# A change to a kernel

A Trainium2 kernel in raw Bass. Each change is traced through the code before it is run; then its result is given, and at the end why.

## The inputs

From the reference program:

~~~python
D_MODEL = 1024
BATCH = 1
SEQ = 512
DEPTH = 2
HEAD_DIM = 64
A_WIDTH = D_MODEL // 2
A_HEADS = A_WIDTH // HEAD_DIM
CHUNK = 128
B_WIDTH = D_MODEL // 2
CONV_WIDTH = 31
IN_WIDTH = 2 * A_WIDTH + 2 * B_WIDTH
ATTN_HEADS = D_MODEL // HEAD_DIM
DILATED_PATTERNS = ((128, 1), (512, 4), (2048, 16))
BLOCK = 128
ROPE_THETA = 10000.0
D_FF = 2816
FFN_CONV_WIDTH = 3
EPS = 1e-6
NEG = -1e30
NSA_Q_HEADS = 6
NSA_KV_HEADS = 2
NSA_HPG = NSA_Q_HEADS // NSA_KV_HEADS
NSA_WIDTH = NSA_Q_HEADS * HEAD_DIM
N_BRANCH = 3
NSA_KV_COLS = N_BRANCH * 2 * NSA_KV_HEADS * HEAD_DIM
CMP_BLOCK = 32
CMP_STRIDE = 16
CMP_HIDDEN = 64
SEL_BLOCK = 64
SEL_TOP_N = 16
WINDOW = 512
FORCE_SCORE = 1.0e4
GLA_HEADS = 6
GLA_DK = 32
GLA_DV = 64
GLA_WIDTH = GLA_HEADS * GLA_DV
GLA_GATE_RANK = 16
GLA_GATE_NORM = 16.0
GLA_CHUNK = 64
POOL_WINDOWS = (2, 4, 8, 16)
POOL_GROUPS = 4
POOL_GROUP = 64
POOL_WIDTH = POOL_GROUPS * POOL_GROUP
MIX_WIDTH = NSA_WIDTH + GLA_WIDTH + POOL_WIDTH
D_FF_2 = 4 * D_MODEL
def setup_inputs(seed=0):
    out = dict(first_inputs(seed))
    for name, value in second_inputs(seed + 1).items():
        if name != "x":
            out[name + "_2"] = value
    return out
def setup_inputs(seed=0):
    import zlib
    import numpy as np
    out = dict(_drawn_inputs(seed))
    spreads = {}
    factors = {'even_norm_g': 2.928,
     'even_b_in': 2.966,
     'even_v_ln_g': 8.0,
     'even_v_ln_b': 8.0,
     'even_b_s': 5.792,
     'even_conv_ln_g': 4.707,
     'even_conv_ln_b': 5.315,
     'odd_norm_g': 8.0,
     'ffn_norm_g': 2.909,
     'ffn_conv_b': 2.888,
     'cmp_pos_2': 22.687,
     'gla_b_gate_2': 8.0,
     'gla_norm_g_2': 23.32,
     'pool_scale_2': 22.406,
     'cmp_w1_2': 2.687}
    for name, (base, spread) in spreads.items():
        noise = np.random.default_rng([zlib.crc32(name.encode()), seed]).standard_normal(out[name].shape)
        drawn = base * np.exp(spread * noise) if base else spread * noise
        out[name] = jnp.asarray(drawn.astype(out[name].dtype))
    for name, factor in factors.items():
        out[name] = (out[name] * factor).astype(out[name].dtype)
    return out
~~~

## The kernel

This version passes the check below. Parts that the changes do not touch are left out, as marked.

~~~python
from contextlib import ExitStack
import numpy as np
import concourse.bass as bass
from concourse import mybir
F32 = mybir.dt.float32
F32R = mybir.dt.float32r
I32 = mybir.dt.int32
ALU = mybir.AluOpType
ACT = mybir.ActivationFunctionType
AX = mybir.AxisListType
P = 128
T = 512
TT = T // P
D = 1024
DC = D // P
# ... lines 16 to 22 left out
FF = 2816
FC = FF // P
FF2 = 4096
F2C = FF2 // P
F2H = F2C // 2
HD = 64
PAIRS = D // P
# ... lines 30 to 32 left out
GLA_CHUNK = 64
GLA_CHUNKS = T // GLA_CHUNK
DEPTH2 = 2
# ... lines 36 to 44 left out
Z_TILES = 22
RANK = 16
GLA_DK, GLA_DV = 32, 64
GK = 3 * GLA_DK
POOL_PAD = 16
GATE_ROW = 32
SWAPS = ((Z_KC, 7), (Z_KS, 2), (Z_Q[0], 2), (Z_Q[1], 2), (Z_Q[2], 3), (Z_KW, 7))
E_IN = 0
E_OUT = E_IN + 16
F_UP = [E_OUT + DC, 0]
F_DOWN = [F_UP[0] + 2 * FC, 0]
O_QKV = F_DOWN[0] + FC
O_OUT = O_QKV + 3 * PAIRS
F_UP[1] = O_OUT + DC
F_DOWN[1] = F_UP[1] + 2 * FC
L_IN = [F_DOWN[1] + FC, 0]
L_SLOTS = Z_TILES + DC + 2 * F2C
L_IN[1] = L_IN[0] + L_SLOTS
# ... lines 63 to 85 left out
    TAB_COLS += _w
TAB_EVEN = TAB_AT["swap2"][0]
ROW_BYTES = 2048
# ... lines 89 to 94 stand in the diff
ADD = {n: 2 * HC + 1 + i for i, n in enumerate(LAYER_NORMS)}
ORDER = (2, 3, 4, 5, 6, 7, 0, 1)
CENT = {n: 2 * HC + DC * i for i, n in enumerate(LAYER_NORMS)}
# ... lines 98 to 103 stand in the diff
    NORM[_n] = (_at, _i)
    _at += _w
ROWS, _at = {}, 0
for _n, _w in [("v", HC), ("conv", HC), ("final", DC)] + [(f"ln{a}_{l}", DC) for l in range(DEPTH2) for a in (1, 2)]:
    ROWS[_n] = _at
    _at += _w
H_FILL = {n: DC * i for i, n in enumerate(
    ["even", "even_out", "f0", "odd", "f1"] + [f"{a}{l}" for l in range(DEPTH2) for a in ("in", "out", "up")])}
XR = {n: DC * i for i, n in enumerate(
# ... lines 113 to 115 left out
def make_tables():
# ... lines 117 to 122 left out
    half, half2 = HD // 2, 8
    for base in (0, HD):
# ... lines 125 to 149 left out
    last = CMP_STRIDE * np.arange(N_CMP)[None, None, :] + CMP_BLOCK - 1
    t["cmp_mask"] = np.where(last <= token, 0.0, BIG).reshape(P, TT * N_CMP)
    count, window = np.zeros((P, 2, POOL_PAD)), np.zeros((P, 2))
    for g, w in enumerate((2, 4, 8, 16)):
        rows = slice(HD * (g % 2), HD * (g % 2) + HD)
# ... lines 155 to 159 left out
def program(nc, wstream, xt, vecs, tables, spatial_w, spatial_b, gate_w, pool_w, cmp_w1, cmp_w2, cmp_p, out):
    with ExitStack() as ctx:
        def sb(name, shape, dt=F32, scope=ctx):
            return scope.enter_context(nc.sbuf_tensor(name, shape, dt))
        def sem(name):
            return ctx.enter_context(nc.semaphore(name))
        PS = ctx.enter_context(nc.psum_tensor("PS", [P, 8, T], F32))
        TAB = sb("TAB", [P, TAB_COLS])
        sb("FILL", [P, TAB_FILL])
        X = sb("X", [P, DC, T])
        HH = sb("HH", [P, DC, T], F32R)
        HL = sb("HL", [P, DC, T], F32R)
        RAW = sb("RAW", [P, 2, D])
        WH = sb("WH", [P, 2, D], F32R)
        WL = sb("WL", [P, 2, D], F32R)
# ... lines 175 to 179 left out
        COL = sb("COL", [P, 4 * TT])
        def vec(name, j=0):
            return VEC[:, VEC_AT[name] + j:VEC_AT[name] + j + 1]
# ... lines 183 to 188 stand in the diff
            CONV = sb("CONV", [P, HC, T], scope=even)
            SIG = sb("SIG", [P, T], scope=even)
            U = sb("U", [P, HC, T], scope=even)
# ... lines 192 to 197 left out
            ZE = sb("ZE", [P, 2, T], scope=even)
            RSTDV = sb("RSTDV", [P, T], scope=even)
# ... lines 200 to 208 stand in the diff
        ZF = NBF[:, 4:6, :]
        with ExitStack() as odd:
            sb("FILLO", [P, SCOPE_FILL], scope=odd)
            NBO = sb("NBO", [P, DC, T], scope=odd)
            COSR, SINR = NBO[:, 0, :], NBO[:, 1, :]
            OH = sb("OH", [P, PAIRS, T], F32R, scope=odd)
            OL = sb("OL", [P, PAIRS, T], F32R, scope=odd)
# ... lines 216 to 277 left out
        with ExitStack() as ffn2:
# ... lines 279 to 282 left out
            MH2 = sb("MH2", [P, F2H, T], F32R, scope=ffn2)
            ML2 = sb("ML2", [P, F2H, T], F32R, scope=ffn2)
        w_loaded = [sem("w_loaded0"), sem("w_loaded1")]
        w_hi = sem("w_hi")
        w_lo = sem("w_lo")
        tile_done = sem("tile_done")
# ... lines 289 to 293 left out
        y_done = sem("y_done")
        x_ready = sem("x_ready")
        h_hi = sem("h_hi")
        h_lo = sem("h_lo")
# ... lines 298 to 326 left out
        f_mlo = sem("f_mlo")
# ... lines 328 to 402 left out
        q_lo = sem("q_lo")
# ... lines 404 to 410 left out
        def _(sp):
            def load_x(n):
                w = DC // X_PARTS
                sp.dma_start(X[:, n * w:(n + 1) * w, :], xt[:, n * w:(n + 1) * w, :]).then_inc(x_loaded[n], 16)
            sp.dma_start(RAW[:, 0, :], wstream[0:P, :]).then_inc(w_loaded[0], 16)
# ... lines 416 to 420 left out
            sp.dma_start(RAW[:, 1, :], wstream[P:2 * P, :]).then_inc(w_loaded[1], 16)
# ... lines 422 to 425 left out
            with sp.Fori(1, SLOTS // 2) as i:
                for b in range(2):
                    sp.wait_ge(w_lo, 2 * i + b - 1)
                    sp.dma_start(RAW[:, b, :], wstream[bass.ds((2 * i + b) * P, P), :]).then_inc(w_loaded[b], 16)
            for n in range(DC):
                sp.wait_ge(x_new, DC * (2 * DEPTH2 - 1) + n + 1)
                sp.dma_start(out[:, n, :], X[:, n, :]).then_inc(out_stored, 16)
            sp.wait_ge(out_stored, 16 * DC)
        @block.gpsimd
        def _(pool):
            pool.memset(CB[:, :, 0:PAD], 0.0).then_inc(e_pad, 1)
            pool.wait_ge(s_loaded, 32)
            pool.affine_select(out=WS[:], in_=WS[:], pattern=[[0, 2 * HC], [1, P]], base=0, channel_multiplier=-1,
# ... lines 439 to 445 stand in the diff
                pool.memset(AT[:], 0.0).then_inc(m_zero, 1)
                for n in range(2):
                    pool.wait_ge(z_kept, Z_TILES * l + Z_PU[n] + 1)
# ... lines 449 to 451 left out
                    for dst in (PA, PD) if n == 0 else (PA, PD, PA, PD):
                        first = 2 * width - 1
# ... lines 454 to 456 left out
                    for half, win in ((0, PA), (1, PD)):
                        rows = slice(half * HD, (half + 1) * HD)
                        early = tab("inv_count")[rows, n * POOL_PAD:(n + 1) * POOL_PAD]
# ... lines 460 to 467 left out
                        last = pool.tensor_tensor(u[:, 2 * POOL_PAD:], win[rows, 2 * POOL_PAD:], u[:, 2 * POOL_PAD:],
                                                  ALU.subtract)
                    last.then_inc(p_sum, 1)
        @block.scalar
        def _(act):
            def split_hi(i, c, first=False):
                b = c % 2
                act.wait_ge(w_loaded[b], 16 * (i + c // 2 + 1))
# ... lines 476 to 481 stand in the diff
                    act.activation(buf[:, n, :], src[:, n, :], ACT.Square).then_inc(n_sq, 1)
            def bring_root(nm):
                n = NORM[nm][1]
                act.activation(WARM[:, n:n + 1], tab("ones")[:, 0:1], ACT.Sqrt)
            def root(nm, bank, width):
                n = NORM[nm][1]
                eps = tab("eps")[:, 1:2] if nm.startswith("ln") else tab("eps")[:, 0:1]
                act.wait_ge(n_sum, n + 1)
                if nm == "conv":
                    act.activation(STD[:], PS[:, bank, :], ACT.Sqrt, scale=1.0 / width, bias=eps).then_inc(n_std, 1)
                else:
                    act.activation(COL[:, COL_STD:COL_STD + TT], PS[:, bank, 0:TT], ACT.Sqrt, scale=1.0 / width, bias=eps)\
                       .then_inc(n_std, 1)
            def rows_hi(buf, base):
                for n in range(DC):
                    act.wait_ge(n_row, base + n + 1)
                    act.activation(HH[:, n, :], buf[:, n, :], ACT.Copy).then_inc(h_hi, 1)
# ... lines 499 to 509 stand in the diff
            split_hi(0, 1, first=True)
            root("even", 2, D)
            for j in range(HC):
                split_hi(0, 2 * j + 2)
                split_hi(0, 2 * j + 3)
# ... lines 515 to 524 left out
            def y_high(n):
                act.wait_ge(e_y, n + 1)
                act.activation(HH[:, n, :], Y[:, n, :], ACT.Copy).then_inc(h_hi, 1)
# ... lines 528 to 548 left out
            for t in range(TT):
                act.wait_ge(e_vt, t + 1)
                act.activation(VTOK[:, t, :], PS[:, 2 + t, :], ACT.Copy).then_inc(e_vtok, 1)
# ... lines 552 to 559 left out
            root("conv", 7, HALF)
            y_high(2)
            y_high(3)
            for n in range(HC):
                if n % 2 == 0:
                    split_hi(0, E_OUT + 2 + n // 2)
                act.wait_ge(n_row, ROWS["conv"] + n + 1)
                act.activation(Y[:, HC + n, :], NB[:, n, :], ACT.Silu, scale=vec("even_conv_ln_g", n),
# ... lines 568 to 581 stand in the diff
                    if b == 0 and not first:
                        act.wait_ge(f_silu, FC * l + i)
                    w = VEC[:, bass.ds(VEC_AT[cv] + 8 * i + 4 * b, 4)]
                    act.wait_ge(f_z, 2 * FC * l + 2 * i + b + 1)
                    act.activation(ACCS[:, b, :], ZF[:, b, :], ACT.Identity, scale=w[:, 2:3], bias=w[:, 3:4]).then_inc(f_acc, 1)
                def gate(i):
                    act.wait_ge(f_conv, 2 * FC * l + 2 * i + 1)
                    act.activation(SG[:], ACCS[:, 0, :], ACT.Silu).then_inc(f_silu, 1)
                def high(i):
                    act.wait_ge(f_mid, FC * l + i + 1)
                    act.activation(MH[:, bass.ds(i, 1), :], MID[:], ACT.Copy).then_inc(f_mhi, 1)
# ... lines 593 to 597 left out
                with act.Fori(1, FC) as i:
                    split_hi(base + i, 2)
                    last_tap(i, 0)
                    high(i - 1)
                    split_hi(base + i, 3)
                    last_tap(i, 1)
                    gate(i)
                high(FC - 1)
                down = F_DOWN[l] // 2
# ... lines 607 to 613 stand in the diff
                    for e in range(2):
                        w = (i + 1) * P
                        act.wait_ge(at_max, 8 * u + 2 * q + e + 1)
# ... lines 617 to 619 left out
            def keep_pt(u, PT=PT):
                for e in range(2):
                    act.wait_ge(at_pt, 2 * u + e + 1)
                    act.activation(PT[:, e, :], head_banks(e)[:, 0:1280], ACT.Copy).then_inc(at_ptc, 1)
            bring_root("odd")
            fill_scaled(NBO, "odd_norm_g", new_x("odd"))
            def raw(dst, side, scale, m, c, b):
                act.wait_ge(tile_done, O_QKV + 6 * m + c + 1)
# ... lines 628 to 636 left out
            def keep_vt(j, b):
                act.wait_ge(o_turn, j + 1)
                act.activation(VT[:], PS[:, b, :].rearrange("p (a b) -> p a b", a=TT), ACT.Copy).then_inc(o_vt, 1)
# ... lines 640 to 652 left out
            def heads_out(j):
                act.wait_ge(at_o, j + 1)
                act.activation(OH[:, bass.ds(j, 1), :], PS[:, 2, :], ACT.Copy).then_inc(o_hi, 1)
# ... lines 656 to 664 left out
            def pair_step(m, r):
# ... lines 666 to 676 left out
                split_hi(base + 3 * m, c + 3)
                high_q(j + 1)
            with act.Fori(0, PAIRS // 2 - 1) as m:
                for r in range(2):
                    pair_step(m, r)
            pair_step(PAIRS // 2 - 1, 0)
            exps(PAIRS - 1)
# ... lines 684 to 696 stand in the diff
                squares(NB2, X, range(DC), n_cent, CENT[nm])
                root(nm, 2, D)
                bias = nm.replace("_", "_b")
                for n in range(DC):
                    act.wait_ge(n_row, ROWS[nm] + n + 1)
                    if fill is not None:
                        act.activation(HH[:, n, :], NB2[:, n, :], ACT.Identity, bias=vec(bias, n)).then_inc(h_hi, 1)
                    act.activation(X[:, n, :], NB2[:, n, :], ACT.Identity, bias=vec(bias, n)).then_inc(x_new, 1)
            def mix_layer(l):
                z0 = L_IN[l]
# ... lines 707 to 727 left out
                def hi(s):
                    split_hi(0, z0 + s)
                def take(s):
                    act.wait_ge(tile_done, z0 + s + 1)
# ... lines 732 to 772 left out
                def keep_compressed():
                    act.wait_ge(c_kv, l + 1)
                    act.activation(KCS[:], PS[:, 5, 0:N_CMP], ACT.Copy)
                    act.activation(VCS[:], PS[0:N_CMP, 6, 0:P], ACT.Copy).then_inc(c_kept, 1)
# ... lines 777 to 779 left out
                def cmp_keep(jj):
                    act.wait_ge(c_t, NSA_PAIRS * l + jj + 1)
                    act.activation(PTC, PS[0:N_CMP, 5:7, :], ACT.Copy).then_inc(c_ptc, 1)
# ... lines 783 to 786 left out
                def keep_gla_keys():
# ... lines 788 to 790 left out
                    act.activation(view[:, 1, :], PS[:, 7, 0:4 * GK], ACT.Copy).then_inc(g_ktok, 1)
# ... lines 792 to 807 left out
                def mix_high(c):
# ... lines 809 to 816 left out
                    act.activation(HH[:, c, :], mixed(c), ACT.Copy).then_inc(h_hi, 1)
# ... lines 818 to 896 left out
                hi(23)
                mix_high(4)
                act.wait_ge(z_kept, Z_TILES * (l + 1))
                for n in range(3):
                    og = ZT[:, Z_OG + n, :]
                    ins = act.activation(og, og, ACT.Silu)
# ... lines 903 to 910 stand in the diff
                    done = F2C * l + F2H * half
                    with act.Fori(0, F2H // 2) as i:
                        for b in range(2):
                            act.wait_ge(tile_done, up + 2 * i + b + 1)
                            act.activation(RB[:, b, :], PS[:, b, :], ACT.Relu).then_inc(q_relu, 1)
# ... lines 916 to 925 stand in the diff
                square_ffn(l)
                layer_norm(f"ln2_{l}", None if l == DEPTH2 - 1 else H_FILL[f"in{l + 1}"])
        @block.tensor
        def _(pe):
            def project(i, c, bank=None, beside=None):
                b = c % 2
                bank = b if bank is None else bank
                pe.wait_ge(w_lo, 2 * i + c + 1)
                for k in range(DC):
# ... lines 935 to 940 left out
                    if k == DC - 1:
                        last.then_inc(tile_done, 1)
            def add_rows(i, c, rh, rl, first, final, frees=None, order=ORDER):
                b = c % 2
                pe.wait_ge(w_lo, 2 * i + c + 1)
                for n in order if first else range(DC):
                    if frees and n in frees:
                        pe.wait_ge(*frees[n])
                    w = slice(n * P, (n + 1) * P)
                    pe.matmul(PS[:, n, :], WH[:, b, w], rh, start=first, stop=False)
                    pe.matmul(PS[:, n, :], WH[:, b, w], rl, start=False, stop=False)
                    last = pe.matmul(PS[:, n, :], WL[:, b, w], rh, start=False, stop=final)
# ... lines 953 to 958 stand in the diff
                    pe.matmul(PS[:, bank, :], tab("ones"), buf[:, n, :], start=(q == 0), stop=(q == len(waits) - 1))\
                      .then_inc(done, 1)
            def sum_tokens(buf, n, bank, final):
                for t in range(TT):
                    last = pe.matmul(PS[:, bank, t:t + 1], buf[:, n, t * P:(t + 1) * P], tab("ones")[:, 0:1],
                                     start=(n == 0 and t == 0), stop=(final and t == TT - 1))
                return last
            def widen(nm, col, bank):
                pe.wait_ge(n_col, WIDE[nm])
# ... lines 968 to 971 left out
            def sum_squares(buf, n, bank, nm, final):
                pe.wait_ge(n_sq, NORM[nm][0] + n + 1)
                if nm == "conv":
                    last = pe.matmul(PS[:, bank, :], tab("ones"), buf[:, n, :], start=(n == 0), stop=final)
                else:
# ... lines 977 to 982 stand in the diff
                for step in range(DC + behind):
                    for b in range(tiles):
                        k = step - b * behind
# ... lines 986 to 996 stand in the diff
                        sum_squares(buf, step - behind, 2, nm, step == DC + 1)
            pe.wait_ge(c_loaded, 32)
            first_tiles(0, H_FILL["even"], 1, NB, "even")
            def tile(s, beside=None):
                if s >= 2:
                    pe.wait_ge(e_z, s - 1)
                project(0, s, beside=beside)
# ... lines 1004 to 1037 left out
                                         VTOK[:, t, h * HD:(h + 1) * HD], WS[:, h, :], start=True, stop=True)
                last.then_inc(e_mix, 1)
            sum_rows(CONV, 6, [(0, e_conv, 2 * TAPS), (1, e_conv, 2 * TAPS), (3, e_kept3, 1), (2, e_conv, 3 * TAPS)], n_add)
# ... lines 1041 to 1053 stand in the diff
                        pe.wait_ge(f_z, 2 * FC * l + 2 * i + b - 1)
                        project(base + i, b)
                down = F_DOWN[l] // 2
                done = 2 * FC * (l + 1)
                for b in range(2):
                    pe.wait_ge(f_mlo, FC * l + b + 1)
                    add_rows(down, b, MH[:, b, :], ML[:, b, :], b == 0, False,
                             {0: (f_z, done - 1), 1: (f_z, done)} if b == 0 else None)
                with pe.Fori(1, FC // 2 - 1) as i:
                    for b in range(2):
# ... lines 1064 to 1073 stand in the diff
                    w = (i + 1) * P
                    for e in range(2):
                        bank = 2 + 3 * e + ROW_AT[i] // T
                        if i and bank in frees:
                            pe.wait_ge(*frees[bank])
                        short(head_banks(e)[:, ROW_AT[i]:ROW_AT[i] + w], e, slice(i * P, w), slice(0, w), i > 0)
# ... lines 1080 to 1135 left out
            with pe.Fori(0, PAIRS // 2 - 1) as m:
# ... lines 1137 to 1139 left out
            turn_p(PAIRS - 1)
            values(PAIRS - 1, VT)
            for k in range(DC):
# ... lines 1143 to 1158 stand in the diff
                    sum_squares(NB2, n, 2, nm, n == DC - 1)
                widen(nm, COL_RSTD, 3)
            def mix_layer(l):
                z0 = L_IN[l]
                def tile(s):
                    if s == Z_OG:
                        kept(s - 1)
                    elif s == Z_OG + 1:
# ... lines 1167 to 1170 left out
                def kept(s):
                    pe.wait_ge(z_kept, Z_TILES * l + s + 1)
# ... lines 1173 to 1195 left out
                def hidden(kv):
                    pe.wait_ge(c_tb, 2 * l + kv + 1)
                    for t in range(CMP_BLOCK):
                        for g in range(2):
                            rows = slice(g * HD, (g + 1) * HD)
# ... lines 1201 to 1215 left out
                def cmp_scores(jj):
                    pe.wait_ge(c_kept, l + 1)
                    pe.wait_ge(r_done, 6 * l + 3 + jj)
                    for i in range(TT):
                        for e in range(2):
                            rows = slice(e * HD, (e + 1) * HD)
# ... lines 1222 to 1268 left out
                def chunk_states():
                    pe.wait_ge(g_ktok, l + 1)
                    pe.wait_ge(g_vtok, l + 1)
                    for a in range(2):
                        for c in range(GLA_CHUNKS - 1):
                            rows = slice((c % 2) * GLA_CHUNK, (c % 2 + 1) * GLA_CHUNK)
# ... lines 1275 to 1282 left out
                def within(n):
# ... lines 1284 to 1287 left out
                    for t in range(TT):
                        cols = slice(t * P, (t + 1) * P)
                        for e in range(2):
                            a, h = divmod(2 * n + e, 3)
                            rows = slice(h * GLA_DK, (h + 1) * GLA_DK)
# ... lines 1293 to 1295 left out
                def gla_values(n):
# ... lines 1297 to 1305 left out
                    for c in range(1, GLA_CHUNKS):
                        cols = slice(c * GLA_CHUNK, (c + 1) * GLA_CHUNK)
                        for e in range(2):
                            a, h = divmod(2 * n + e, 3)
                            rows = slice(h * GLA_DK, (h + 1) * GLA_DK)
# ... lines 1311 to 1387 left out
                unit_scores(5, {4: (p_y, 2 * l + 1), 5: (c_ptc, 3 * l + 3), 7: (p_y, 2 * l + 2)})
                tile(21)
# ... lines 1390 to 1399 stand in the diff
                    done = F2C * l + F2H * half
                    if half:
                        pe.wait_ge(x_ready, XR[f"half{l}"] + 1)
                        project(up // 2, 0)
                        pe.wait_ge(x_ready, XR[f"half{l}"] + 2)
                        project(up // 2, 1)
                    else:
                        first_tiles(up // 2, H_FILL[f"up{l}"], 2)
                    with pe.Fori(1, F2H // 2) as i:
                        for b in range(2):
                            pe.wait_ge(q_relu, done + 2 * i + b - 1)
                            project(up // 2 + i, b)
                    down = (up + F2H) // 2
                    if half:
                        pe.wait_ge(x_ready, XR[f"half{l}"] + DC)
                    for b in range(2):
                        pe.wait_ge(q_lo, done + b + 1)
                        add_rows(down, b, MH2[:, b, :], ML2[:, b, :], b == 0, False,
                                 {0: (q_relu, done + F2H - 1), 1: (q_relu, done + F2H)} if b == 0 else None)
                    with pe.Fori(1, F2H // 2 - 1) as i:
                        for b in range(2):
# ... lines 1421 to 1426 stand in the diff
                        add_rows(down + F2H // 2 - 1, b, MH2[:, k, :], ML2[:, k, :], False, b == 1)
            for l in range(DEPTH2):
                mix_layer(l)
                layer_norm(f"ln1_{l}")
                square_ffn(l)
                layer_norm(f"ln2_{l}")
        @block.vector
        def _(dve):
            def split_lo(i, c):
# ... lines 1436 to 1441 stand in the diff
                dve.drain()
            def centre(buf, order, mu=MU[:]):
                for n in order:
                    dve.tensor_tensor(buf[:, n, :], buf[:, n, :], mu, ALU.subtract).then_inc(n_cent, 1)
            def inverse_root(nm):
                dve.wait_ge(n_std, NORM[nm][1] + 1)
                dve.reciprocal(COL[:, COL_RSTD:COL_RSTD + TT], COL[:, COL_STD:COL_STD + TT]).then_inc(n_col, 1)
            def keep_rstd(nm):
                dve.wait_ge(n_wide, WIDE[nm])
                dve.tensor_copy(RSTD[:], PS[:, 3, :])
                dve.drain()
            def rows(buf, src, gain, fill):
                dve.wait_ge(n_wide, WIDE["final"])
# ... lines 1455 to 1460 left out
            def low(buf, n, fill):
                dve.wait_ge(h_hi, fill + n + 1)
                dve.tensor_tensor(HL[:, n, :], buf[:, n, :], HH[:, n, :].bitcast(F32), ALU.subtract).then_inc(h_lo, 1)
            def low_scaled(n, gain, fill):
                dve.wait_ge(h_hi, fill + n + 1)
                dve.scalar_tensor_tensor(HL[:, n, :], X[:, n, :], vec(gain, n), HH[:, n, :].bitcast(F32), ALU.mult,
                                         ALU.subtract).then_inc(h_lo, 1)
            def add_out(out_no, last_slot, scale=None, gain=None, fill=None):
                for n in range(DC):
                    if n < DC - 1:
                        dve.wait_ge(y_done, (DC - 1) * out_no + n + 1)
                    else:
                        dve.wait_ge(tile_done, last_slot + 1)
                    if scale is None:
                        dve.tensor_tensor(X[:, n, :], X[:, n, :], PS[:, n, :], ALU.add).then_inc(x_ready, 1)
                    else:
                        dve.scalar_tensor_tensor(X[:, n, :], X[:, n, :], scale, PS[:, n, :], ALU.mult, ALU.add)\
                           .then_inc(x_ready, 1)
                    if gain and n:
# ... lines 1480 to 1486 stand in the diff
            split_lo(0, 1)
            inverse_root("even")
            keep_rstd("even")
            def normed(s):
                dve.wait_ge(tile_done, s + 1)
# ... lines 1492 to 1529 left out
            done = 0
# ... lines 1531 to 1563 left out
            for n in (2, 3):
                low(Y, n, H_FILL["even_out"])
# ... lines 1566 to 1568 left out
            for n in range(HC):
                dve.tensor_tensor(NB[:, n, :], CONV[:, n, :], RSTDV[:], ALU.mult).then_inc(n_row, 1)
            for n in range(HC):
# ... lines 1572 to 1579 stand in the diff
                base = F_UP[l] // 2
                cv = f"ffn_conv{l}"
                split_lo(base, 1)
                inverse_root(f"f{l}")
                keep_rstd(f"f{l}")
                def normed(i, b, first=False):
                    if not first:
                        dve.wait_ge(f_conv, 2 * FC * l + 2 * i + b - 1)
                    dve.wait_ge(tile_done, 2 * (base + i) + b + 1)
                    dve.tensor_tensor(ZF[:, b, :], PS[:, b, :], RSTD[:], ALU.mult).then_inc(f_z, 1)
                def taps(i, b):
                    w = VEC[:, bass.ds(VEC_AT[cv] + 8 * i + 4 * b, 4)]
                    dve.wait_ge(f_acc, 2 * FC * l + 2 * i + b + 1)
# ... lines 1593 to 1598 left out
                def gated(i, first=False):
                    if not first:
                        dve.wait_ge(f_mlo, FC * l + i)
                    dve.wait_ge(f_conv, 2 * FC * l + 2 * i + 2)
                    dve.wait_ge(f_silu, FC * l + i + 1)
                    dve.tensor_tensor(MID[:], SG[:], ACCS[:, 1, :], ALU.mult).then_inc(f_mid, 1)
                def gated_low(i):
                    dve.wait_ge(f_mhi, FC * l + i + 1)
                    dve.tensor_tensor(ML[:, bass.ds(i, 1), :], MID[:], MH[:, bass.ds(i, 1), :].bitcast(F32), ALU.subtract)\
                       .then_inc(f_mlo, 1)
# ... lines 1609 to 1621 left out
                pair(1, first=True)
                with dve.Fori(2, FC) as i:
                    pair(i)
                gated(FC - 1)
                gated_low(FC - 1)
                down = F_DOWN[l] // 2
# ... lines 1628 to 1634 stand in the diff
                for q, i in enumerate(ROW_ORDER):
                    for e in range(2):
                        w = (i + 1) * P
                        row = slice(ROW_AT[i], ROW_AT[i] + w)
# ... lines 1639 to 1678 left out
            def normed_v(m, c, b):
                dve.wait_ge(tile_done, O_QKV + 6 * m + c + 1)
# ... lines 1681 to 1698 left out
            def pair_step(m, r):
# ... lines 1700 to 1709 left out
                split_lo(base + 3 * m, c + 3)
                low_q(j + 1)
                normed_v(m, c + 2, c % 2)
            with dve.Fori(0, PAIRS // 2 - 1) as m:
                for r in range(2):
                    pair_step(m, r)
            pair_step(PAIRS // 2 - 1, 0)
# ... lines 1717 to 1724 stand in the diff
            inverse_root("final")
            rows(X, X, "final_norm_g", H_FILL["in0"])
            def layer_norm(nm, fill, slot=None):
                dve.wait_ge(n_add, ADD[nm])
                dve.tensor_scalar(COL[:, COL_MEAN:COL_MEAN + TT], PS[:, 0, 0:TT], 1.0 / D, None, ALU.mult).then_inc(n_col, 1)
                if slot:
                    split_lo(0, slot)
                dve.wait_ge(n_wide, WIDE["mean_" + nm])
                centre(X, range(DC), PS[:, 1, :])
                inverse_root(nm)
                dve.wait_ge(n_wide, WIDE[nm])
                gain, bias = nm.replace("_", "_g"), nm.replace("_", "_b")
                for n in range(DC + 1):
# ... lines 1738 to 1740 left out
                    if n and fill is not None:
                        dve.wait_ge(h_hi, fill + n)
                        dve.scalar_tensor_tensor(HL[:, n - 1, :], NB2[:, n - 1, :], vec(bias, n - 1), HH[:, n - 1, :].bitcast(F32),
                                                 ALU.add, ALU.subtract).then_inc(h_lo, 1)
            def mix_layer(l):
                z0 = L_IN[l]
                def lo(s):
                    split_lo(0, z0 + s)
                def kept(s):
                    dve.wait_ge(z_kept, Z_TILES * l + s + 1)
                def gate_logs():
                    dve.wait_ge(g_soft, l + 1)
                    ls = LS[:].rearrange("p (a b) c -> p a (b c)", a=2)
                    dve.scalar_tensor_tensor(ls, PS[:, 2:4, 0:4 * GK], 0.0, ls, ALU.min, ALU.subtract).then_inc(g_ls, 1)
# ... lines 1755 to 1808 left out
                def cmp_soft(jj):
# ... lines 1810 to 1823 left out
                    dve.tensor_tensor(PC[:], PC[:], least, ALU.subtract).then_inc(c_sm, 1)
# ... lines 1825 to 1899 left out
                def mix_low(c):
                    dve.wait_ge(h_hi, H_FILL[f"out{l}"] + c + 1)
                    dve.tensor_tensor(HL[:, c, :], mixed(c), HH[:, c, :].bitcast(F32), ALU.subtract).then_inc(h_lo, 1)
# ... lines 1903 to 1975 left out
                mix_low(4)
                for n in range(3):
# ... lines 1978 to 1985 stand in the diff
                    up = L_IN[l] + Z_TILES + DC + half * 2 * F2H
                    done = F2C * l + F2H * half
                    with dve.Fori(0, F2H // 2) as i:
                        for b in range(2):
                            dve.wait_ge(q_relu, done + 2 * i + b + 1)
                            dve.tensor_tensor(SB[:, b, :], RB[:, b, :], RB[:, b, :], ALU.mult).then_inc(q_sq, 1)
                            split_lo(up // 2 + i, b + 2)
                            dve.wait_ge(q_hi, done + 2 * i + b + 1)
                            dve.tensor_tensor(ML2[:, bass.ds(2 * i + b, 1), :], SB[:, b, :],
                                              MH2[:, bass.ds(2 * i + b, 1), :].bitcast(F32), ALU.subtract).then_inc(q_lo, 1)
                    last = l == DEPTH2 - 1 and half == 1
# ... lines 1997 to 2004 stand in the diff
            for l in range(DEPTH2):
                mix_layer(l)
                layer_norm(f"ln1_{l}", H_FILL[f"up{l}"], L_IN[l] + Z_TILES + DC + 1)
                square_ffn(l)
                if l < DEPTH2 - 1:
                    layer_norm(f"ln2_{l}", H_FILL[f"in{l + 1}"], L_IN[l + 1] + 1)
# ... lines 2011 to 2017 left out
def lay_out(a):
# ... lines 2019 to 2022 left out
    def ffn(l):
        up = a["ffn_w_up"][l]
# ... lines 2025 to 2030 left out
    for l in range(DEPTH2):
# ... lines 2032 to 2035 left out
        first = np.concatenate([rank, none[:, :GATE_ROW - RANK], gates, none[:, :P - GATE_ROW - gates.shape[1]]], 1)
# ... lines 2037 to 2044 left out
        up, down = _by_columns(a["w_up_2"][l]), a["w_down_2"][l]
        half = F2H * P
# ... lines 2047 to 2092 left out
~~~

## The check

Each version is built for the chip and then run in the instruction-level simulator with its race detector on. The run must end, and the outputs must be finite and agree with the reference within bounds. A version can fail by a data race, a semaphore race, a deadlock, NaN or inf, wrong values, a read of memory that it has not written, or a refusal by the build. The simulator fills memory that was never written with NaN and refuses most reads of bytes that still belong to an earlier tile.

## Change 1, to the kernel above

~~~diff
--- before.py
+++ after.py
@@ -89,6 +89,7 @@
 SMALL = 128
 TAB_FILL = (-SMALL - (TAB_COLS + 7) // 8 * 32) % ROW_BYTES // 4
 SCOPE_FILL = (-((VEC_COLS + 7) // 8 * 32) - 128) % ROW_BYTES // 4
+EARLY_FILL = SCOPE_FILL + (6 * T + 2 * FC * T)
 UNIT0 = [PAIRS, PAIRS + 2 * NSA_PAIRS]
 UNITS = 2 * NSA_PAIRS
 LAYER_NORMS = [f"ln{a}_{l}" for l in range(DEPTH2) for a in (1, 2)]
@@ -98,6 +99,7 @@
 WIDE = {k: i + 1 for i, k in enumerate(["even", "v", "f0", "odd", "f1", "final"]
                                        + [k for n in LAYER_NORMS for k in ("mean_" + n, n)])}
 COL_MEAN, COL_STD, COL_RSTD = 0, TT, 2 * TT
+LAG = 3
 NORM, _at = {}, 0
 for _i, (_n, _w) in enumerate([("even", DC), ("v", HC), ("conv", HC), ("f0", DC), ("odd", DC), ("f1", DC), ("final", DC)]
                               + [(f"ln{a}_{l}", DC) for l in range(DEPTH2) for a in (1, 2)]):
@@ -183,6 +185,9 @@
         def tab(name):
             at, w = TAB_AT[name]
             return TAB[:, at:at + w]
+        with ExitStack() as early:
+            sb("FILLW", [P, EARLY_FILL], scope=early)
+            WX = sb("WX", [P, 2, D], F32R, scope=early)
         with ExitStack() as even:
             NB = sb("NB", [P, DC, T], scope=even)
             CB = sb("CB", [P, HC, PAD + T], scope=even)
@@ -200,9 +205,12 @@
         TAPD = Y[:].rearrange("p a b -> p (a b)")[:, 0:TAPS * P].rearrange("p (k m) -> p k m", m=P)
         with ExitStack() as ffn:
             sb("FILLF", [P, SCOPE_FILL], scope=ffn)
-            NBF = sb("NBF", [P, DC, T], scope=ffn)
+            NBF = sb("NBF", [P, 6, T], scope=ffn)
             MH = sb("MH", [P, FC, T], F32R, scope=ffn)
             ML = sb("ML", [P, FC, T], F32R, scope=ffn)
+        with ExitStack() as ffn_start:
+            sb("FILLS", [P, SCOPE_FILL + 6 * T], scope=ffn_start)
+            SQF = sb("SQF", [P, DC, T], scope=ffn_start)
         ACCS = NBF[:, 0:2, :]
         SG = NBF[:, 2, :]
         MID = NBF[:, 3, :]
@@ -439,7 +447,7 @@
                                compare_op=ALU.is_ge, fill=0.0).then_inc(e_mask, 1)
             pool.wait_ge(r_loaded, 32)
             for l in range(DEPTH2):
-                pool.wait_ge(tile_done, L_IN[l])
+                pool.wait_ge(tile_done, L_IN[l] + 1)
                 for dst, src in ((GW, gate_w), (PW, pool_w), (W2, cmp_w2), (CP, cmp_p), (W1, cmp_w1)):
                     pool.dma_start(dst[:], src[l]).then_inc(m_loaded, 16)
                 pool.memset(PU[:, :, 0:POOL_PAD], 0.0)
@@ -476,6 +484,11 @@
                 if not first:
                     act.wait_ge(tile_done, 2 * i + c - 1)
                 act.activation(WH[:, b, :], RAW[:, b, :], ACT.Copy).then_inc(w_hi, 1)
+            def early_hi(s):
+                act.wait_ge(w_loaded[0], 16 * (s // 2 + 1))
+                if s:
+                    act.wait_ge(tile_done, s - 2)
+                act.activation(WX[:, 0, :], RAW[:, 0, :], ACT.Copy).then_inc(w_hi, 1)
             def squares(buf, src, order, ready, base):
                 for q, n in enumerate(order):
                     act.wait_ge(ready, base + q + 1)
@@ -499,11 +512,13 @@
             def fill_scaled(buf, gain, waits):
                 for n in range(DC):
                     act.wait_ge(*waits[n])
+                    if n == DC - 2 and gain == "ffn_norm_g0":
+                        act.wait_ge(tile_done, F_UP[0])
                     act.activation(HH[:, n, :], X[:, n, :], ACT.Identity, scale=vec(gain, n)).then_inc(h_hi, 1)
                     act.activation(buf[:, n, :], X[:, n, :], ACT.Square).then_inc(n_sq, 1)
             def new_x(nm):
                 return [(x_ready, XR[nm] + n + 1) for n in range(DC)]
-            split_hi(0, 0, first=True)
+            early_hi(0)
             act.wait_ge(c_loaded, 32)
             bring_root("even")
             fill_scaled(NB, "even_norm_g", [(x_loaded[n * X_PARTS // DC], 16) for n in range(DC)])
@@ -568,14 +583,15 @@
                                bias=vec("even_conv_ln_b", n))
                 act.drain()
                 act.activation(HH[:, HC + n, :], Y[:, HC + n, :], ACT.Copy).then_inc(h_hi, 1)
-            for k in range(4, DC + 1):
+            for k in range(4, DC):
                 split_hi(0, E_OUT + k)
+            early_hi(F_UP[0])
             act.wait_ge(r_loaded, 32)
             def conv_ffn(l):
                 base = F_UP[l] // 2
                 cv = f"ffn_conv{l}"
                 bring_root(f"f{l}")
-                fill_scaled(NBF, f"ffn_norm_g{l}", new_x(f"f{l}"))
+                fill_scaled(SQF, f"ffn_norm_g{l}", new_x(f"f{l}"))
                 split_hi(base, 1)
                 root(f"f{l}", 2, D)
                 def last_tap(i, b, first=False):
@@ -607,7 +623,7 @@
                 with act.Fori(1, FC // 2) as i:
                     for b in range(2):
                         split_hi(down + i, b)
-                split_hi(down + FC // 2, 0)
+                early_hi(F_DOWN[l] + FC)
             conv_ffn(0)
             def exps(u, PB=PB, NEGMAX=NEGMAX, SUM=SUM):
                 for q, i in enumerate(ROW_ORDER):
@@ -684,13 +700,14 @@
             keep_vt(PAIRS - 1, 1)
             keep_pt(PAIRS - 1)
             heads_out(PAIRS - 1)
-            for k in range(DC):
-                split_hi(0, O_OUT + k + 1)
+            for k in range(1, DC):
+                split_hi(0, O_OUT + k)
+            early_hi(F_UP[1])
             conv_ffn(1)
             bring_root("final")
-            squares(NBF, X, range(DC), x_ready, XR["final"])
+            squares(SQF, X, range(DC), x_ready, XR["final"])
             split_hi(0, L_IN[0] + 1)
-            root("final", 2, D)
+            root("final", 0, D)
             rows_hi(X, ROWS["final"])
             def layer_norm(nm, fill):
                 bring_root(nm)
@@ -903,8 +920,10 @@
                 ins.then_inc(g_sil, 1)
                 for c in range(5, DC):
                     mix_high(c)
-                for k in range(2, DC + 2):
+                for k in range(2, DC):
                     hi(Z_TILES + k)
+                early_hi(z0 + Z_TILES + DC)
+                hi(Z_TILES + DC + 1)
             def square_ffn(l):
                 for half in range(2):
                     up = L_IN[l] + Z_TILES + DC + half * 2 * F2H
@@ -916,10 +935,15 @@
                             split_hi(up // 2 + i, b + 2)
                             act.wait_ge(q_sq, done + 2 * i + b + 1)
                             act.activation(MH2[:, bass.ds(2 * i + b, 1), :], SB[:, b, :], ACT.Copy).then_inc(q_hi, 1)
-                    last = l == DEPTH2 - 1 and half == 1
-                    with act.Fori(1, F2H // 2 + (0 if last else 1)) as i:
+                    with act.Fori(1, F2H // 2) as i:
                         for b in range(2):
                             split_hi((up + F2H) // 2 + i, b)
+                    if not half:
+                        split_hi(0, up + 2 * F2H)
+                        split_hi(0, up + 2 * F2H + 1)
+                    elif l < DEPTH2 - 1:
+                        early_hi(L_IN[l + 1])
+                        split_hi(0, L_IN[l + 1] + 1)
             for l in range(DEPTH2):
                 mix_layer(l)
                 layer_norm(f"ln1_{l}", H_FILL[f"up{l}"])
@@ -953,6 +977,20 @@
                     if final and n != DC - 1:
                         last.then_inc(y_done, 1)
                 last.then_inc(tile_done, 1)
+            def add_pair(i, rows, beside=None):
+                pe.wait_ge(w_lo, 2 * i + 2)
+                for n in range(DC):
+                    w = slice(n * P, (n + 1) * P)
+                    for b, (rh, rl) in enumerate(rows):
+                        pe.matmul(PS[:, n, :], WH[:, b, w], rh, start=False, stop=False)
+                        pe.matmul(PS[:, n, :], WH[:, b, w], rl, start=False, stop=False)
+                        last = pe.matmul(PS[:, n, :], WL[:, b, w], rh, start=False, stop=(b == 1))
+                        if n == DC - 1:
+                            last.then_inc(tile_done, 1)
+                        elif b:
+                            last.then_inc(y_done, 1)
+                    if beside and n >= LAG:
+                        beside(n - LAG)
             def sum_rows(buf, bank, waits, done):
                 for q, (n, *wait) in enumerate(waits):
                     pe.wait_ge(*wait)
@@ -977,6 +1015,8 @@
                     last = sum_tokens(buf, n, bank, final)
                 if final:
                     last.then_inc(n_sum, 1)
+            def first_weights(b, w):
+                return (WX[:, 0, w], WX[:, 1, w]) if b == 0 else (WH[:, b, w], WL[:, b, w])
             def first_tiles(i, fill, tiles, buf=None, nm=None):
                 pe.wait_ge(w_lo, 2 * i + tiles)
                 behind = DC // 2 if tiles == 2 else 2 if buf else 0
@@ -986,11 +1026,12 @@
                         if not 0 <= k < DC:
                             continue
                         w = slice(k * P, (k + 1) * P)
+                        wh, wl = first_weights(b, w)
                         pe.wait_ge(h_hi, fill + k + 1)
-                        pe.matmul(PS[:, b, :], WH[:, b, w], HH[:, k, :], start=(k == 0), stop=False)
-                        pe.matmul(PS[:, b, :], WL[:, b, w], HH[:, k, :], start=False, stop=False)
+                        pe.matmul(PS[:, b, :], wh, HH[:, k, :], start=(k == 0), stop=False)
+                        pe.matmul(PS[:, b, :], wl, HH[:, k, :], start=False, stop=False)
                         pe.wait_ge(h_lo, fill + k + 1)
-                        last = pe.matmul(PS[:, b, :], WH[:, b, w], HL[:, k, :], start=False, stop=(k == DC - 1))
+                        last = pe.matmul(PS[:, b, :], wh, HL[:, k, :], start=False, stop=(k == DC - 1))
                         if k == DC - 1:
                             last.then_inc(tile_done, 1)
                     if buf and step >= behind:
@@ -1041,13 +1082,15 @@
             for n in range(HC):
                 sum_squares(NB, n, 7, "conv", n == HC - 1)
             frees = {n: (e_y, n - 1) for n in (3, 4, 5)} | {7: (n_std, NORM["conv"][1] + 1), 0: (e_z, 16)}
-            for k in range(DC):
+            for k in range(DC - 2):
                 pe.wait_ge(h_lo, H_FILL["even_out"] + k + 1)
-                add_rows(0, E_OUT + k, HH[:, k, :], HL[:, k, :], k == 0, k == DC - 1, frees if k == 0 else None,
+                add_rows(0, E_OUT + k, HH[:, k, :], HL[:, k, :], k == 0, False, frees if k == 0 else None,
                          (2, 3, 6, 0, 1, 4, 5, 7))
+            pe.wait_ge(h_lo, H_FILL["even_out"] + DC)
+            add_pair((E_OUT + DC - 2) // 2, [(HH[:, k, :], HL[:, k, :]) for k in (DC - 2, DC - 1)])
             def conv_ffn(l):
                 base = F_UP[l] // 2
-                first_tiles(base, H_FILL[f"f{l}"], 1, NBF, f"f{l}")
+                first_tiles(base, H_FILL[f"f{l}"], 1, SQF, f"f{l}")
                 project(base, 1, beside=(1, f"f{l}", COL_RSTD, 3))
                 with pe.Fori(1, FC) as i:
                     for b in range(2):
@@ -1064,10 +1107,9 @@
                         k = 2 * i + b
                         pe.wait_ge(f_mlo, FC * l + 2 * i + b + 1)
                         add_rows(down + i, b, MH[:, bass.ds(k, 1), :], ML[:, bass.ds(k, 1), :], False, False)
-                for b in range(2):
-                    k = FC - 2 + b
-                    pe.wait_ge(f_mlo, FC * l + k + 1)
-                    add_rows(down + FC // 2 - 1, b, MH[:, k, :], ML[:, k, :], False, b == 1)
+                pe.wait_ge(f_mlo, FC * (l + 1))
+                add_pair(down + FC // 2 - 1, [(MH[:, k, :], ML[:, k, :]) for k in (FC - 2, FC - 1)],
+                         lambda n: sum_squares(SQF, n, 0, "final", False) if l else None)
             conv_ffn(0)
             def scores(short, full, frees):
                 for i in ROW_ORDER:
@@ -1143,16 +1185,19 @@
                 pe.wait_ge(o_lo, k + 1)
                 if k == 0:
                     pe.wait_ge(o_lo, DC)
-                add_rows(0, O_OUT + k, OH[:, k, :], OL[:, k, :], k == 0, k == DC - 1)
+                if k < DC - 2:
+                    add_rows(0, O_OUT + k, OH[:, k, :], OL[:, k, :], k == 0, False)
+            add_pair((O_OUT + DC - 2) // 2, [(OH[:, k, :], OL[:, k, :]) for k in (DC - 2, DC - 1)])
             conv_ffn(1)
-            pe.wait_ge(x_ready, XR["final"] + 3)
-            for n in range(DC):
-                sum_squares(NBF, n, 2, "final", n == DC - 1)
+            for n in range(DC - LAG, DC):
+                sum_squares(SQF, n, 0, "final", n == DC - 1)
             widen("final", COL_RSTD, 3)
+            def sum_ready(nm, n):
+                pe.wait_ge(x_ready, XR[nm] + n + 1)
+                return sum_tokens(X, n, 0, n == DC - 1)
             def layer_norm(nm):
-                for n in range(DC):
-                    pe.wait_ge(x_ready, XR[nm] + n + 1)
-                    last = sum_tokens(X, n, 0, n == DC - 1)
+                for n in range(DC - LAG, DC):
+                    last = sum_ready(nm, n)
                 last.then_inc(n_add, 1)
                 widen("mean_" + nm, COL_MEAN, 1)
                 for n in range(DC):
@@ -1390,10 +1435,13 @@
                 unit_values(5)
                 cmp_values(2)
                 frees = {0: (z_kept, Z_TILES * (l + 1)), 2: (u_acc, UNITS * (l + 1)), 3: (c_acc, 3 * l + 3)}
-                for k in range(DC):
+                for k in range(DC - 2):
                     pe.wait_ge(h_lo, H_FILL[f"out{l}"] + k + 1)
-                    add_rows(0, z0 + Z_TILES + k, HH[:, k, :], HL[:, k, :], k == 0, k == DC - 1, frees if k == 0 else None,
+                    add_rows(0, z0 + Z_TILES + k, HH[:, k, :], HL[:, k, :], k == 0, False, frees if k == 0 else None,
                              (4, 5, 6, 7, 0, 1, 3, 2))
+                pe.wait_ge(h_lo, H_FILL[f"out{l}"] + DC)
+                add_pair((z0 + Z_TILES + DC - 2) // 2, [(HH[:, k, :], HL[:, k, :]) for k in (DC - 2, DC - 1)],
+                         lambda n: sum_ready(f"ln1_{l}", n))
             def square_ffn(l):
                 for half in range(2):
                     up = L_IN[l] + Z_TILES + DC + half * 2 * F2H
@@ -1421,6 +1469,11 @@
                             k = 2 * i + b
                             pe.wait_ge(q_lo, done + 2 * i + b + 1)
                             add_rows(down + i, b, MH2[:, bass.ds(k, 1), :], ML2[:, bass.ds(k, 1), :], False, False)
+                    if half:
+                        pe.wait_ge(q_lo, done + F2H)
+                        add_pair(down + F2H // 2 - 1, [(MH2[:, k, :], ML2[:, k, :]) for k in (F2H - 2, F2H - 1)],
+                                 lambda n: sum_ready(f"ln2_{l}", n))
+                        continue
                     for b in range(2):
                         k = F2H - 2 + b
                         pe.wait_ge(q_lo, done + k + 1)
@@ -1436,6 +1489,9 @@
                 b = c % 2
                 dve.wait_ge(w_hi, 2 * i + c + 1)
                 dve.tensor_tensor(WL[:, b, :], RAW[:, b, :], WH[:, b, :].bitcast(F32), ALU.subtract).then_inc(w_lo, 1)
+            def early_lo(s):
+                dve.wait_ge(w_hi, s + 1)
+                dve.tensor_tensor(WX[:, 1, :], RAW[:, 0, :], WX[:, 0, :].bitcast(F32), ALU.subtract).then_inc(w_lo, 1)
             def mean(bank, width, ready, count):
                 dve.wait_ge(ready, count)
                 dve.tensor_scalar(MU[:], PS[:, bank, :], 1.0 / width, None, ALU.mult)
@@ -1480,7 +1536,7 @@
                         low_scaled(n - 1, gain, fill)
                 if gain:
                     low_scaled(DC - 1, gain, fill)
-            split_lo(0, 0)
+            early_lo(0)
             dve.wait_ge(c_loaded, 32)
             for n in range(DC):
                 low_scaled(n, "even_norm_g", H_FILL["even"])
@@ -1572,8 +1628,9 @@
                 if n % 2 == 0:
                     split_lo(0, E_OUT + 2 + n // 2)
                 low(Y, HC + n, H_FILL["even_out"])
-            for k in range(4, DC + 1):
+            for k in range(4, DC):
                 split_lo(0, E_OUT + k)
+            early_lo(F_UP[0])
             dve.wait_ge(r_loaded, 32)
             add_out(0, E_OUT + DC - 1, gain="ffn_norm_g0", fill=H_FILL["f0"])
             def conv_ffn(l, out_no, gain, fill):
@@ -1628,7 +1685,7 @@
                 with dve.Fori(1, FC // 2) as i:
                     for b in range(2):
                         split_lo(down + i, b)
-                split_lo(down + FC // 2, 0)
+                early_lo(F_DOWN[l] + FC)
                 add_out(out_no, F_DOWN[l] + FC - 1, gain=gain, fill=fill)
             conv_ffn(0, 1, "odd_norm_g", H_FILL["odd"])
             def maxima(u, mask, PB=PB, NEGMAX=NEGMAX, SUM=SUM):
@@ -1717,8 +1774,9 @@
             maxima(PAIRS - 1, "dilated")
             divide(PAIRS - 1)
             heads_low(PAIRS - 1)
-            for k in range(DC):
-                split_lo(0, O_OUT + k + 1)
+            for k in range(1, DC):
+                split_lo(0, O_OUT + k)
+            early_lo(F_UP[1])
             add_out(2, O_OUT + DC - 1, gain="ffn_norm_g1", fill=H_FILL["f1"])
             conv_ffn(1, 3, None, None)
             split_lo(0, L_IN[0] + 1)
@@ -1978,8 +2036,9 @@
                     gla_gate(n)
                 for c in range(5, DC):
                     mix_low(c)
-                for k in range(2, DC + 1):
+                for k in range(2, DC):
                     lo(Z_TILES + k)
+                early_lo(z0 + Z_TILES + DC)
                 add_out(4 + 3 * l, z0 + Z_TILES + DC - 1, ALPHA)
             def square_ffn(l):
                 for half in range(2):
@@ -1997,8 +2056,10 @@
                     with dve.Fori(1, F2H // 2) as i:
                         for b in range(2):
                             split_lo((up + F2H) // 2 + i, b)
-                    if not last:
-                        split_lo((up + F2H) // 2 + F2H // 2, 0)
+                    if not half:
+                        split_lo(0, up + 2 * F2H)
+                    elif not last:
+                        early_lo(L_IN[l + 1])
                     add_out(5 + 3 * l + half, up + 2 * F2H - 1, None if half else ALPHA)
                     if not half:
                         split_lo((up + F2H) // 2 + F2H // 2, 1)
~~~

### Trace

1. Hunks in order.
- Constants: `EARLY_FILL` and `LAG = 3`.
- New buffer `WX` [P,2,D], placed after a fill of SCOPE_FILL + 50T. `NBF` shrinks from 8T to 6T, so `MH` and `ML` move down 2T. `SQF` (8T) starts at 6T, over `MH[0..7]`.
- Pool: weight DMAs wait for `L_IN[l] + 1`.
- ACT: `early_hi`; an extra wait in `fill_scaled`; slots 0, 24, 90, 122, 188, 218, 282, 312 go to `WX`; final squares in `SQF`, root from bank 0; the square-FFN loop tail is split.
- PE: `add_pair`, `first_weights`, `sum_ready`; the last two down slots of five kinds of projection become a pair, some with sums beside them in bank 0.
- DVE: `early_lo` at the same slots.

2. Slot numbers. E_OUT=16, F_UP[0]=24, F_DOWN[0]=68, O_QKV=90, O_OUT=114, F_UP[1]=122, F_DOWN[1]=166, L_IN[0]=188, L_IN[1]=282. Every early slot is even, so `RAW[:, 0, :]` is the right source and `16 * (s // 2 + 1)` the right count.

3. Do ACT and DVE still walk every slot once?
- Even: `range(4, DC)` gives 20..23, then 24; the old range gave 20..24.
- Odd: 115..121, then 122.
- Mix, l=0: ACT 212..217, 218, 219. DVE 212..217, 218, with 219 in `layer_norm`.
- Square FFN, half 0, up=218: the up loop splits 220..235, the down loop 236..249, then 250, 251. Half 1, up=250: down loop to 281, then 282, 283; DVE does 282 early and 283 in its layer norm.
- The last half stops at 375.
The w_hi and w_lo counts therefore keep slot order.

4. Does each reader take the right copy? Half 1 uses `project(up // 2, 0)`, which reads `WH`, and slot 250 is made by `split_hi`: consistent. Slots 0, 24, 122, 218 and 312 are read by `first_tiles`, which takes `WX` for b=0. The readers of slots 90, 188 and 282 stand in omitted lines; nothing printed contradicts `first_tiles` there.

5. Is `WX` overwritten too soon? `early_hi(24)` waits tile_done >= 22, while the last reader was slot 0. The gaps at 90, 122, 188, 218, 282 and 312 are also at least 30 slots. `early_lo` follows w_hi, hence the same wait. The PE read waits w_lo.

6. `WX` shares bytes with other scopes. Could DVE still read a mix buffer when `early_hi(218)` writes? tile_done >= 216 covers only h_lo for chunks 0..5, so `mix_low(6)` and `mix_low(7)` are not covered by it. But the load of slot 218 waits `w_lo` >= 2*109-1 = 217, which includes DVE's slot 216, issued after `mix_low(7)`; its completion counts because ScalarE and VectorE queues are strict FIFO. The same chain serves slot 24 (needs slot 22's low part, after the Y lows) and slot 122 (needs slot 120, after `heads_low`). This closes through `sp.wait_ge(w_lo, 2 * i + b - 1)`.

7. Pool DMAs into GW..W1 could land on `WX` while slot 188 is read. `pool.wait_ge(tile_done, L_IN[l] + 1)` holds them until that tile ends, count 189, and 283 for l=1. Does it deadlock? Slot 188 needs w_lo and the h fills from ACT and DVE; no printed line makes those wait on Pool. Closed, on the printed lines.

8. `add_pair` counters. n=0..6: y_done once, at b=1, so 7 per output, matching `(DC - 1) * out_no + n + 1`. n=7: tile_done twice, b=0 then b=1. When slot s is counted, all reads of `WH[:, 0]` are complete, since TensorE matmuls finish in program order. The split of slot s+1 needs tile_done >= s, all earlier slots: for 23 it needs 22, met after k=5. The pair waits w_lo 24. No cycle.

9. The pair reads `HH[:, 6]` and `HH[:, 7]` up to its last bank, while y_done lets ACT refill HH for f0. Chunks 0..5 were consumed by earlier slots. At n=6 the new `act.wait_ge(tile_done, F_UP[0])` waits for 24, the whole pair; the gain string matches `f"ffn_norm_g{l}"` for l=0. DVE writes `HL[:, 6]` after h_hi. f1 and odd pairs read OH/OL or MH/ML, so HH is free. After the mix pair, HH is rewritten only after n_row, behind all the sums.

10. `SQF` at f1: its bytes 6T..14T cover NBO[6,7] (0..8T) and OH[0..5] (8T..14T). The pair still reads OH[6,7] at 14T..16T and OL[6,7] at 22T..24T. OH[0..5] were read by earlier slots, before any y_done of this output. At "final", SQF lies on MH[0..7] while the pair reads MH[20,21]: disjoint. At f1, MH[0] is next written only after RSTD, which needs all sums. For odd, NBO[6,7] covers MH[0,1], read long before x_ready 7. Closed.

11. Sums beside the pair: could bank 0 still be in use? At n=3 `beside(0)` waits x_ready for chunk 0, so DVE has finished reading bank 0. The PSUM page of the Trainium skill says that a first_mm clears bits over the bank it writes only; bank 0's projection group is closed and banks 1..7 are untouched. Calls run n=3..7, giving chunks 0..4; then `range(DC - LAG, DC)` gives 5..7. The last call needs x_ready 5, and y_done for n=4 is already posted. DVE reaches `add_out` after `early_lo`, whose ACT half needs no more of tile_done than s-2; at the last output it comes after `split_lo` of slot 375, whose ACT half needs no more of it than 374.

12. The final norm waits n_sq instead. ACT runs `early_hi(188)` (tile_done 186), then the squares, before `split_hi(0, L_IN[0] + 1)`, which needs 188. So ACT does not block on the pair. The root reads bank 0; slot 188's matmul into bank 0 waits h_hi from `rows_hi`, behind n_row and n_std. No bank conflict follows. `widen` into bank 3 follows n_col, after every x_ready.

13. Half 1 of the square FFN: `pe.wait_ge(q_lo, done + F2H)` covers all 16 chunks, and `continue` skips only the old tail. In half 0 the old tail remains.

14. Space: ffn plus WX is 50T + 8 KiB = 108 KiB after the fill, against 104 KiB before; X, HH, HL, RAW, WH, WL take 72 KiB. The table and vector widths are omitted, so the total cannot be formed. Slot 0's `WX` write has no wait; the even scope's printed buffers (8+4+4+1+4+2+1 = 24T, plus padding) lie far below 50T, and six omitted lines would have to fill the rest.

15. Weighing. No printed line yields a fault. The riskiest new access is ACT's write of `WX` over the mix scope at slot 218, closed by the w_lo wait behind the RAW reload; next is the HH refill in f0, closed by the added tile_done wait. Residual doubt lies in omitted scope sizes and the omitted readers of slots 90, 188 and 282. The forecast is a pass.

Verdict before the run: it passes the check (chance of passing: 83 in 100).

### Result

The version passed the check. It also gave the right result on a Trainium2 chip.

## Why change 1 passed

A near version failed with a data race:

~~~text
RaceCondition: Single-core race (core 0)
WRITE(HH) without proper synchronization with prior op READ(HH) which is PE instruction #720, but this WRITE is only synchronized with PE instructions through #717.
Prior Instruction I-3221 :  PE Matmult out=[dt.float32@PS_set+3584:[[4096, 128], [1, 512]]] in=[dt.float32r@HH_set+3072:[[4096, 128], [1, 512]], dt.float32r@WL_set+896:[[2048, 128], [1, 128]]] start_tensor_calc=False stop_tensor_calc=False tile_size=(128, 128) tile_position=(0, 0)  update:S[tile_done]++1
[cut]
~~~

From that version to this one:

~~~diff
--- before.py
+++ after.py
@@ -513,4 +513,6 @@
                 for n in range(DC):
                     act.wait_ge(*waits[n])
+                    if n == DC - 2 and gain == "ffn_norm_g0":
+                        act.wait_ge(tile_done, F_UP[0])
                     act.activation(HH[:, n, :], X[:, n, :], ACT.Identity, scale=vec(gain, n)).then_inc(h_hi, 1)
                     act.activation(buf[:, n, :], X[:, n, :], ACT.Square).then_inc(n_sq, 1)
@@ -706,5 +708,5 @@
             squares(SQF, X, range(DC), x_ready, XR["final"])
             split_hi(0, L_IN[0] + 1)
-            root("final", 2, D)
+            root("final", 0, D)
             rows_hi(X, ROWS["final"])
             def layer_norm(nm, fill):
@@ -1108,5 +1110,5 @@
                 pe.wait_ge(f_mlo, FC * (l + 1))
                 add_pair(down + FC // 2 - 1, [(MH[:, k, :], ML[:, k, :]) for k in (FC - 2, FC - 1)],
-                         lambda n: sum_squares(SQF, n, 2, "final", False) if l else None)
+                         lambda n: sum_squares(SQF, n, 0, "final", False) if l else None)
             conv_ffn(0)
             def scores(short, full, frees):
@@ -1189,5 +1191,5 @@
             conv_ffn(1)
             for n in range(DC - LAG, DC):
-                sum_squares(SQF, n, 2, "final", n == DC - 1)
+                sum_squares(SQF, n, 0, "final", n == DC - 1)
             widen("final", COL_RSTD, 3)
             def sum_ready(nm, n):
~~~

The tightest place is the refill of `HH` for f0 while the even output's `add_pair` still reads it. `add_pair` goes bank by bank, so `HH[:, 6, :]` is read for bank 7 after `y_done` has been raised for banks 0 to 6. DVE can then add chunk 6 and raise `x_ready`, on which ACT's fill of chunk 6 waits.

The near version's message names this pair. I-3221, PE #720, writes bank 7 (PS+3584) from `HH`+3072, chunk 6, and `WL`+896, half 0, columns from 896. It is the third matmul of n = 7, b = 0. The write was ordered only through #717, by recount the last matmul of n = 6, which raises `y_done`. The message does not print the writer; it is likely the ACT fill at n = 6.

The differing line `act.wait_ge(tile_done, F_UP[0])` waits for 24. #720 raises the count to 23 and the end of b = 1 raises it to 24, so both are covered. Chunks 0 to 5 were read by slots 16 to 21, and chunk 7's `x_ready` already rests on `tile_done` 24. The rule, from the message, is that an engine's write must be synchronized with another engine's prior read. The simulator and the chip run both passed for this version; the near version on a chip is not run.

The trace in hindsight. The forecast was right. Step 9 names the pair's read of `HH[:, 6]` up to the last bank and the added wait for 24, the pair that the near version's message reports.

Step 14 is false where it says "Slot 0's `WX` write has no wait": `early_hi(0)` waits `w_loaded[0]` >= 16; what it lacks is a `tile_done` wait.

Step 4 left the readers of slots 90, 188 and 282 to omitted lines, step 7 rested on printed lines only for the absence of a deadlock, and step 14 could not form the space total. The build and the passing run settle these for this version.

To carry over. When two accumulation slots are merged bank by bank, the first slot's operand stays in use until the last bank. Check that whoever refills it waits for that last matmul, not for the per-bank signal before it.
